# A change to a kernel

A Trainium2 kernel in raw Bass. Each change is traced through the code before it is run; then its result is given, and at the end why.

## The inputs

From the reference program:

~~~python
D_MODEL = 1024
BATCH = 1
SEQ = 256
DEPTH = 2
GDN_HEADS = 4
GDN_DK = 128
GDN_DV = 128
CONV_WIDTH = 4
GDN_CHUNK = 64
ATT_HEADS = 4
ATT_DH = 128
IDX_HEADS = 4
IDX_DH = 64
TOPK_MAX = 256
Q_BLOCK = 128
GLA_HEADS = 4
GLA_DK = D_MODEL // 2 // GLA_HEADS
GLA_DV = D_MODEL // GLA_HEADS
GLA_RANK = 16
GLA_TAU = 16.0
GLA_CHUNK = 64
N_GROUPS = 4
EXPERTS_PER_GROUP = 8
N_EXPERTS = N_GROUPS * EXPERTS_PER_GROUP
TOP_K_EXPERTS = 2
D_EXPERT = 512
MOE_BLOCK = 128
ROPE_THETA = 10000.0
EPS = 1e-6
GDN_QK = GDN_HEADS * GDN_DK
GDN_V = GDN_HEADS * GDN_DV
ATT_W = ATT_HEADS * ATT_DH
EVEN_SPLITS = [GDN_QK, GDN_QK, GDN_V, GDN_V, GDN_HEADS, GDN_HEADS,
               ATT_W, ATT_W, ATT_W, IDX_HEADS * IDX_DH, IDX_DH, IDX_HEADS]
EVEN_IN = int(sum(EVEN_SPLITS))
EVEN_MIX = GDN_V + ATT_W
ODD_SPLITS = [GLA_HEADS * GLA_DK, GLA_HEADS * GLA_DK, GLA_HEADS * GLA_DV,
              GLA_HEADS * GLA_DV, GLA_RANK]
ODD_IN = int(sum(ODD_SPLITS))
ODD_MIX = GLA_HEADS * GLA_DV
def setup_inputs(seed=0):
    out = dict(first_inputs(seed))
    for name, value in second_inputs(seed + 1).items():
        if name != "x":
            out[name + "_2"] = value
    return out
def setup_inputs(seed=0):
    import zlib
    import numpy as np
    out = dict(_drawn_inputs(seed))
    spreads = {}
    factors = {'norm_mix': 3.481,
     'norm_ffn': 2.97,
     'gdn_dt_bias': 8.0,
     'gdn_out_norm': 7.42,
     'gla_b_gate2': 4.635,
     'gla_out_norm': 8.0,
     'router_group_b': 8.0,
     'router_exp_b': 6.865,
     'hawk_norm_2': 6.181,
     'hawk_gate_a_b_2': 8.0,
     'hawk_gate_x_b_2': 8.0,
     'hawk_mem_norm_2': 8.0,
     'nsa_norm_2': 8.0,
     'nsa_pe_k_2': 8.0,
     'nsa_pe_v_2': 12.903,
     'nsa_mem_norm_2': 8.0,
     'final_norm_2': 7.961}
    for name, (base, spread) in spreads.items():
        noise = np.random.default_rng([zlib.crc32(name.encode()), seed]).standard_normal(out[name].shape)
        drawn = base * np.exp(spread * noise) if base else spread * noise
        out[name] = jnp.asarray(drawn.astype(out[name].dtype))
    for name, factor in factors.items():
        out[name] = (out[name] * factor).astype(out[name].dtype)
    return out
~~~

## The kernel

This version passes the check below. Parts that the changes do not touch are left out, as marked.

~~~python
from contextlib import ExitStack
import numpy as np
import concourse.bass as bass
from concourse import mybir
F32 = mybir.dt.float32
I32 = mybir.dt.int32
U32 = mybir.dt.uint32
ALU = mybir.AluOpType
ACT = mybir.ActivationFunctionType
AX = mybir.AxisListType
P = 128
T = 256
TT = T // P
D = 1024
KD = D // P
# ... lines 16 to 19 left out
SLOT = 4096
RING = 6
# ... lines 22 to 28 left out
FE = 512
FT = FE // P
LEVELS = 7
CAP = 32
# ... lines 33 to 38 left out
NSA_H = 16
# ... lines 40 to 103 left out
    for at, dim in ((C_INV, 128), (C_INV + 64, IDX_DH)):
# ... lines 105 to 108 left out
        self.sem, self.n, self.start = sem, 0, 0
    def up(self, k=1):
        self.n += k
        return self.sem
    def at(self, k):
        return self.start + k
class Stage:
    def __init__(self, whole, met):
        self.whole, self.met = whole, met
# ... lines 118 to 120 left out
    def __exit__(self, *error):
        together = self.met.n + 3
        def meet(engine):
            engine.drain().then_inc(self.met.up(), 1)
            engine.wait_ge(self.met.sem, together)
# ... lines 126 to 141 left out
def program(nc, A, consts, dists, out, last_stage=None):
    with ExitStack() as ctx, ExitStack() as end:
        names = {}
        def sb(stack, name, shape, dt=F32):
            names[name] = names.get(name, 0) + 1
            return stack.enter_context(nc.sbuf_tensor(name if names[name] == 1 else f"{name}_{names[name]}", shape, dt))
        def sem(name):
            return ctx.enter_context(nc.semaphore(name))
# ... lines 150 to 152 left out
        hT = sb(ctx, "hT", [P, KD, T])
# ... lines 154 to 176 left out
        def col(name, k0=0, n=None):
            table, where = (colA, COL_A) if name in COL_A else (colB, COL_B)
            at, rows = where[name]
            return table[:, at + k0:at + (rows if n is None else k0 + n)]
        vector_steps = Signal(sem("vector_steps"))
        scalar_steps = Signal(sem("scalar_steps"))
        landed = [Signal(sem(f"slot{i}_landed")) for i in range(RING)]
        chunk_used = Signal(sem("chunk_used"))
        chunks = []
        def cols_of(w, k0, nk, parts):
            width = sum(n for _, n in parts)
            dmas, at = [], 0
            for c0, n in parts:
                src = w[k0 * P:(k0 + nk) * P, c0:c0 + n].rearrange("(k p) n -> p k n", p=P)
                dmas.append((at, n, src))
                at += n
            chunks.append((nk, width, dmas))
        first = {}
# ... lines 195 to 209 stand in the diff
        def vector_chunk(layer, j):
            vector_chunks.append((len(chunks), layer, j))
            ada_chunk(layer, j)
        even_at, gla_at = [], []
        for layer in range(2):
# ... lines 215 to 270 left out
        met = Signal(sem("stage_met"))
        whole = end.enter_context(nc.Block())
        landed_at = {}
        freed = {}
        issued = [0]
        def slot(c):
            nk, width, _ = chunks[c]
            return ring[:, c % RING, 0:nk * width].rearrange("p (k n) -> p k n", k=nk)
        def whole_slot(c):
            return ring[:, c % RING, :]
        def load_chunk(sp, c):
            for at, n, src in chunks[c][2]:
                dst = whole_slot(c) if at is None else slot(c)[:, :, at:at + n]
                sp.dma_start(dst, src).then_inc(landed[c % RING].up(16), 16)
            landed_at[c] = landed[c % RING].n
        for c in range(len(chunks)):
            before = landed_at.get(c - RING, 0)
            landed_at[c] = before + 16 * len(chunks[c][2])
        def fill_ring(sp, last):
            while issued[0] < min(len(chunks), last + 1 + RING):
                c = issued[0]
                if c >= RING:
                    s, n = freed[c - RING]
                    sp.wait_ge(s, n)
# ... lines 295 to 298 left out
        def frees(c0, n):
            for j in range(n):
                freed[c0 + j] = (chunk_used.sem, chunk_used.n + j + 1)
        signals = {}
        def signal(name):
            s = signals.setdefault(name, None) or Signal(sem(name))
            signals[name] = s
            s.start = s.n
            return s
        memory_kv = sb(ctx, "gates0", [P, 2, D])
        st_first = ctx.enter_context(ExitStack())
        router_w = sb(st_first, "router_w", [P, 2, KD, GROUPS + EXPERTS])
# ... lines 311 to 316 stand in the diff
        memory_kT = {name: memory_kv[:, n, 0:512].rearrange("p (m t) -> p m t", m=2) for n, name in enumerate(("hawk", "nsa"))}
        memory_v = {name: memory_kv[:, n, 512:].rearrange("p (t d) -> p t d", t=TT) for n, name in enumerate(("hawk", "nsa"))}
        def turn_tiles(pe, src, per_bank):
            for b in range(4):
                for k in (2 * b, 2 * b + 1):
                    for t in range(TT):
                        at = (k % 2) * T + t * P
                        last = nc.tensor.transpose(bank[b][:, at:at + P], src[:, t, k * P:(k + 1) * P], ident)
# ... lines 325 to 328 left out
        def condition_products(c, dst, cond, bias=None):
# ... lines 330 to 340 left out
        def head_stage(rowsA, rowsB, cond):
            c0 = first["ada_first"]
            frees(c0, 4)
            with ExitStack() as st:
                xn = sb(st, "xn", [P, TT, D])
                stat = sb(st, "stat", [P, 3, TT])
                parts = sb(st, "mod_parts", [P, 4, 512])
# ... lines 348 to 353 left out
                with Stage(whole, met) as block:
                    @block.sync
                    def _(sp):
                        sp.dma_start(kc[:, 0:C_EARLY], consts[:, 0:C_EARLY]).then_inc(consts_in.up(16), 16)
                        for c in range(4):
                            load_chunk(sp, c)
                        sp.dma_start(kc[:, C_EARLY:], consts[:, C_EARLY:]).then_inc(consts_in.up(16), 16)
# ... lines 361 to 365 left out
                    def _(act):
# ... lines 367 to 369 left out
                        act.dma_start(ada_bias[:, 0, 0:2, :], A["ada_b"][0, 0:2 * D].rearrange("(q k p) -> p q k", p=P, k=KD)).then_inc(bias_in.up(16), 16)
# ... lines 371 to 373 left out
                        nc.scalar.activation(xn[:, 1, :], x[:, 1, :], ACT.Square, accum_out=stat[:, 0, 1:2]).then_inc(squared.up(), 1)
# ... lines 375 to 377 left out
                        nc.scalar.activation(xn[:, 1, :], x[:, 1, :], ACT.Identity, scale=stat[:, 0, 1:2]).then_inc(normed.up(), 1)
# ... lines 379 to 381 left out
                        for j in range(4):
                            act.wait_ge(chunk_used.sem, used0 + j + 1)
                            nc.scalar.copy(parts[:, j, :], bank[4 + j][:, :]).then_inc(parts_copied.up(), 1)
                        act.wait_ge(mod_ready.sem, mod_ready.at(1))
                        for k in (2, 3, 6, 7):
                            nc.scalar.activation(hT[:, k, :], bank[k // 2][:, (k % 2) * T:(k % 2 + 1) * T], ACT.Identity, bias=mod[0][:, 1, k:k + 1],
                                                 scale=mod[0][:, 0, k:k + 1])
# ... lines 389 to 465 left out
        def ada_keep(dve, n, banks):
# ... lines 467 to 475 left out
            half, shift = kind // 3, kind % 3 == 0
            row = mod[layer][:, 2 * half + (1 if shift else 0), :]
            ins = nc.vector.tensor_tensor(row, banks[0][:, 0:KD], ada_bias[:, layer, 2 * half + kind % 3, :], ALU.add)
            if not shift:
                ins.then_inc(vector_steps.up(), 1)
                dve.wait_ge(vector_steps.sem, vector_steps.n)
                gain = ffn_gain[:, layer, :] if half else col("norm_mix", 8 * layer, KD)
# ... lines 483 to 501 left out
        def norm_stage(src, gain, shift, dst, load=None, xn=None):
            with ExitStack() as st:
                strided = xn is not None
                if xn is None:
                    xn = sb(st, "xn", [P, TT, D])
# ... lines 507 to 514 left out
                with Stage(whole, met) as block:
# ... lines 516 to 538 left out
                    def _(act):
# ... lines 540 to 547 left out
                        for k in (2, 3, 6, 7):
# ... lines 549 to 553 left out
                            else:
                                nc.scalar.activation(dst[:, k, :], bank[k // 2][:, (k % 2) * T:(k % 2 + 1) * T], ACT.Identity, bias=shift[:, k:k + 1],
                                                     scale=gain[:, k:k + 1])
# ... lines 557 to 602 left out
        def project_stage(c0, plan, src, pairs=4, tensor_work=None, scalar_work=None, vector_work=None, at=None):
            at = at or [c0 + j for j in range(len(plan))]
            for j, c in enumerate(at):
                freed[c] = (chunk_used.sem, chunk_used.n + j + 1)
# ... lines 607 to 610 left out
            with Stage(whole, met) as block:
# ... lines 612 to 615 left out
                def _(pe):
                    for j, (kind, _) in enumerate(plan):
# ... lines 618 to 620 left out
                        project[kind](pe, at[j], pair[j % pairs], src).then_inc(chunk_used.up(), 1)
# ... lines 622 to 636 left out
        def to_tokens(dst, at=0, n=512, scale=1.0, src_at=0):
            return lambda pair: [(dst[:, t, at:at + n], pair[t][:, src_at:src_at + n], scale) for t in range(TT)]
        def to_channels(dst, m0, scale=1.0):
            return lambda pair: [(dst[:, m0 + 2 * b:m0 + 2 * b + 2, :], pair[b][:, :].rearrange("p (m t) -> p m t", m=2), scale)
                                 for b in range(2)]
        def out_stage(c0, parts, src, gate, after):
# ... lines 643 to 647 left out
            with ExitStack() as st:
# ... lines 649 to 654 left out
                if final:
                    row = sb(st, "final_row", [P, D])
                    row_in, stored = signal("gain_row_in"), signal("output_stored")
                    xn = sb(st, "out_squares", [P, TT, D])
                else:
                    gain, shift, dst, xn = (after[name] for name in ("gain", "shift", "dst", "xn"))
                    strided = xn is not None
                    if xn is None:
                        xn = sb(st, "xn", [P, TT, D])
                    cut = 640 if strided else 512
                def columns(t, lo, hi):
                    if not strided:
                        return xn[:, t, lo:hi], x[:, t, lo:hi]
                    return (xn[:, t, :].rearrange("p (k q) -> p q k", k=KD)[:, lo // KD:hi // KD, :],
                            x[:, t, lo:hi].rearrange("p (q k) -> p q k", k=KD))
# ... lines 670 to 675 stand in the diff
                    mem_stat, junk = sb(st, "mem_stat", [P, 3, TT]), after["junk"]
                    mem_in, mem_root, mem_inverse = signal("operands_in"), root, inverse
                with Stage(whole, met) as block:
# ... lines 679 to 684 stand in the diff
                                sp.dma_start(out[0, t * P:(t + 1) * P, :], x[:, t, :]).then_inc(stored.up(16), 16)
                            sp.wait_ge(stored.sem, stored.n)
                    @block.tensor
                    def _(pe):
                        def out_part(t, half):
                            for i, (k0, nk) in enumerate(parts):
                                c = c0 + half * len(parts) + i
# ... lines 692 to 706 left out
                        def modulation(j):
# ... lines 708 to 710 left out
                            condition_products(c0 + n + j, bank[part_banks[j]], cond, after["gates"][j]).then_inc(chunk_used.up(), 1)
# ... lines 712 to 726 left out
                    def _(dve):
                        def add(t, half):
                            if t < TT - 1:
                                dve.wait_ge(part_ready.sem, part_ready.at(half + 1))
                            else:
                                dve.wait_ge(chunk_used.sem, used0 + (half + 1) * len(parts))
                            part = bank[2 * half + t][:, :]
                            if gate is not None:
                                nc.vector.tensor_tensor(gated[:, :], part, gate[:, half * 512:(half + 1) * 512], ALU.mult).then_inc(vector_steps.up(), 1)
                                dve.wait_ge(vector_steps.sem, vector_steps.n)
                                part = gated[:, :]
                            xs = x[:, t, half * 512:(half + 1) * 512]
                            nc.vector.tensor_tensor(xs, xs, part, ALU.add).then_inc(x_added.up(), 1)
                            dve.wait_ge(x_added.sem, x_added.n)
                        def scale(t):
# ... lines 742 to 752 left out
                            else:
                                to, of = columns(t, 0, cut)
                                nc.vector.tensor_scalar(to, of, stat[:, t, 2:3], None, ALU.mult).then_inc(normed.up(), 1)
                        def keep(t):
                            for k in (0, 1, 4, 5):
                                dve.wait_ge(turned.sem, turned.at(4 * t + k // 2 + 1))
                                to = dst[:, k, t * P:(t + 1) * P]
# ... lines 760 to 777 left out
                    def _(act):
# ... lines 779 to 782 left out
                        def scale(t):
                            act.wait_ge(summed.sem, summed.at(t + 1))
                            nc.scalar.activation(stat[:, t, 3:4], stat[:, t, 2:3], ACT.Sqrt, scale=1.0 / D, bias=EPS).then_inc(root.up(), 1)
                            if not final:
                                act.wait_ge(inverse.sem, inverse.at(early + t + 1))
                                to, of = columns(t, cut, D)
                                nc.scalar.activation(to, of, ACT.Identity, scale=stat[:, t, 2:3]).then_inc(normed.up(), 1)
                        def keep(t):
                            for k in (2, 3, 6, 7):
                                act.wait_ge(turned.sem, turned.at(4 * t + k // 2 + 1))
                                to = dst[:, k, t * P:(t + 1) * P]
# ... lines 794 to 820 left out
        def even_mixer(mixed, rowsA, rowsB, cond, acc):
            with ExitStack() as st:
# ... lines 823 to 828 left out
                with ExitStack() as st_att:
# ... lines 830 to 834 left out
                    with ExitStack() as st_raw:
# ... lines 836 to 838 left out
                        room = raw[:, :, :].rearrange("p m t -> p (m t)")
# ... lines 840 to 960 left out
        def sparse_attention(mixed, qr, kr, ir, vb, small, qb, kb, cond, acc, conv, gdn_gates, rn, vec):
            scale = float(P) ** -0.5
            with ExitStack() as st:
# ... lines 964 to 971 left out
                with Stage(whole, met) as block:
# ... lines 973 to 985 left out
                    def _(pe):
                        tiles = [qr[:, :, h, :] for h in range(H)] + [kr[:, :, h, :] for h in range(H)]
                        tiles += [ir[:, :, 2 * m:2 * m + 2, :] for m in range(3)]
                        for n, tile in enumerate(tiles):
                            for t in range(TT):
                                at = (n % 2) * T + t * P
                                src = tile[:, t] if n < 8 else tile[:, t].rearrange("p h d -> p (h d)")
# ... lines 993 to 997 left out
                c0 = first["ada_second"]
                frees(c0, 4)
                used0 = chunk_used.n
                parts = acc[:, :, :, :].rearrange("p a b n -> p (a b) n")
# ... lines 1002 to 1392 left out
        def routing_stage(layer, st, gate_free, routes, parts, gate_halves, mem, plainT, first_sort):
            gains, slots, row, most, spot, late_w, weight = routes
            xn, own_rows, find_members, sort_into, member_ready, sorted_out, rows_copied = first_sort
# ... lines 1396 to 1399 left out
            index = sb(st, "index", [P, TT, 2, 8], U32)
# ... lines 1401 to 1415 left out
            with Stage(whole, met) as block:
# ... lines 1417 to 1484 left out
                def _(dve):
# ... lines 1486 to 1554 left out
                    nc.vector.tensor_scalar(rowf[:, :, :], rowf[:, :, :], -1.0, None, ALU.add).then_inc(vector_steps.up(), 1)
                    dve.wait_ge(vector_steps.sem, vector_steps.n)
                    nc.vector.tensor_copy(row[:, :, :], rowf[:, :, :]).then_inc(vector_steps.up(), 1)
# ... lines 1558 to 1564 stand in the diff
                return signal(f"{name}{layer}")
            with ExitStack() as st:
                gains = sb(st, "route_gains", [P, TT, 2])
# ... lines 1568 to 1572 left out
                weight_rows = sb(st, "weight_rows", [EXPERTS, T])
                hid_free = layer_signal("hidden_free")
# ... lines 1575 to 1583 stand in the diff
                quarters = [slice(h * CAP, (h + 1) * CAP) for h in range(NQ)]
                member_ready, sorted_out, rows_copied = layer_signal("member_ready"), layer_signal("tokens_sorted"), layer_signal("own_rows_copied")
                def find_members(e, q):
                    shape = [P, TT, CAP]
# ... lines 1588 to 1632 left out
                y_stored = gate_in
                start = met.n
# ... lines 1635 to 1653 stand in the diff
                chunk_used.n += len(bounds)
                values_ready, memory_kept, memory_scaled = signal("memory_values_ready"), signal("memory_kept"), signal("memory_scaled")
# ... lines 1656 to 1662 stand in the diff
                        pe.wait_ge(memory_kept.sem, memory_kept.at(2 * n))
                    for t in range(TT):
                        for k in range(KD):
                            last = nc.tensor.matmul(value_bank[:, t * T:(t + 1) * T], of[:, k, t * P:(t + 1) * P], w[:, k, 256:512],
                                                    start=(k == 0), stop=(k == KD - 1))
                    last.then_inc(values_ready.sem, 1)
                    for m in range(2):
                        for k in range(KD):
                            last = nc.tensor.matmul(key_bank[:, m * T:(m + 1) * T], w[:, k, m * P:(m + 1) * P], of[:, k, :],
                                                    start=(k == 0), stop=(k == KD - 1))
# ... lines 1673 to 1679 stand in the diff
                    act.wait_ge(values_ready.sem, values_ready.at(n + 1))
# ... lines 1681 to 1686 stand in the diff
                    if layer:
                        dve.wait_ge(final_row_in.sem, final_row_in.n)
                        dve.wait_ge(x_added.sem, x_added.at(TT))
                        for t in range(TT):
                            nc.vector.tensor_tensor(unscaled_rows[t], x[:, t, :], final_row, ALU.mult).then_inc(row_scaled.up(), 1)
# ... lines 1692 to 1695 left out
                    nc.vector.tensor_scalar(sums[:, 0, :], sums[:, 0, :], EPS * D, None, ALU.add).then_inc(squares.up(), 1)
# ... lines 1697 to 1714 left out
                def norm_scalar(act):
# ... lines 1716 to 1723 left out
                    nc.scalar.activation(roots[:, 0:1 + layer, :], total_sums[:, 0:1 + layer, :], ACT.Sqrt, scale=1.0 / D).then_inc(root.up(), 1)
                    act.wait_ge(inverse.sem, inverse.at(1))
                    nc.scalar.activation(turned_rows[1], unscaled_rows[1], ACT.Identity, scale=roots[:, layer, 1:2]).then_inc(normed.up(), 1)
                    for k in (2, 3, 6, 7):
# ... lines 1728 to 1730 left out
                        else:
                            nc.scalar.activation(hT[:, k, :], turned_bank(k), ACT.Identity, bias=next_shift[:, k:k + 1], scale=next_gain[:, k:k + 1])
                with Stage(whole, met) as block:
                    @block.sync
                    def _(sp):
                        fill_ring(sp, chunk_of(EXPERTS - 1, 2))
                    @block.gpsimd
# ... lines 1738 to 1744 stand in the diff
                            flat_rows = gate_rows[layer].rearrange("e t -> (e t)")
                            with pool.Fori(0, PAIRS - 1) as i:
                                for q in range(2):
                                    e = 2 * i + q
                                    pool.wait_ge(hid_free.sem, hid_free.start + 2 + FT * (e + 1))
                                    pool.dma_start(gate_b[:, q, :], flat_rows[bass.ds((e + 2) * T, T)].partition_broadcast(P))\
                                        .then_inc(gate_in[q].sem, 16)
                        with pool.Else():
                            pool.wait_ge(signals["expert_rows_cleared"].sem, signals["expert_rows_cleared"].n)
                            spots = expert_out.rearrange("r (h n) -> (r h) n", h=NQ)
                            for e in range(EXPERTS - 2):
                                pool.wait_ge(y_copied.sem, e + 1)
                                pool.indirect_dma_start(spots, bass.IndirectOffsetOnAxis(ap=spot[:, e:e + 1], axis=0), own_y[:, e % 2, :], None,
                                                        bounds_check=NQ * EXPERTS * CAP - 1, oob_is_err=False).then_inc(y_stored[e % 2].sem, 16)
                            for q in range(2):
                                pool.wait_ge(y_stored[q].sem, 16 * (PAIRS - 1))
                            for t in range(TT):
                                for n in range(2):
                                    pool.indirect_dma_start(taken[:, t, n, :], None, expert_out,
                                                            bass.IndirectOffsetOnAxis(ap=row[:, t, n:n + 1], axis=0)).then_inc(taken_in[t].sem, 16)
# ... lines 1765 to 1771 stand in the diff
                            def turn_tokens(e):
                                pe.wait_ge(rows_copied.sem, e + 1)
# ... lines 1774 to 1794 left out
                            def two_experts(pair, i, peeled, closing=False):
                                for q in range(2):
# ... lines 1797 to 1801 left out
                                    if closing and q == 1:
# ... lines 1803 to 1806 left out
                                        products(bank[3], q, w3).then_inc(hid_ready.sem, FT)
                                    else:
                                        sort_tokens(e + 1, 1 - q)
                                        weights_in(pe, pair, i, q, 1)
                                        products(bank[3], q, w3).then_inc(hid_ready.sem, FT)
# ... lines 1812 to 1836 left out
                            for a, b in spans(1, PAIRS - 1):
                                if a in after_pair:
                                    memory_products(pe, a, bank[0], bank[7])
                                    pe.wait_ge(memory_kept.sem, memory_kept.at(2 * bounds.index(a) + 2))
# ... lines 1841 to 1846 left out
                        with pe.Else():
# ... lines 1848 to 1855 left out
                            def all_tokens(pair, i):
                                for q in range(2):
                                    e = 2 * i + q
                                    w1, w3, w2 = weights(pair, q)
                                    for part in range(2):
                                        weights_in(pe, pair, i, q, part)
                                    for f in range(FT):
                                        pe.wait_ge(hid_free.sem, hid_free.start + FT * e + f + 1)
                                        for w, b in ((w1, f % 2), (w3, 2 + f % 2)):
                                            for k in range(KD):
                                                last = nc.tensor.matmul(bank[b][:, 0:T], w[:, k, f::FT], hT[:, k, :],
                                                                        start=(k == 0), stop=(k == KD - 1))
                                            if w is w1 and f == FT - 1:
                                                last.then_inc(up_ready.sem, 1)
                                        last.then_inc(hid_ready.sem, 1)
                                    weights_in(pe, pair, i, q, 2)
                                    for f in range(FT):
                                        pe.wait_ge(hid_free.sem, hid_free.start + 2 + FT * e + f + 1)
                                        for t in range(TT):
                                            for half in range(2):
                                                last = nc.tensor.matmul(y[t][half][:, :], hid[:, f, t * P:(t + 1) * P],
# ... lines 1877 to 1883 stand in the diff
                                with pe.Fori(a, b) as i:
                                    all_tokens(a, i)
# ... lines 1886 to 1890 left out
                        hid_ready.n += FT * EXPERTS
                        y_done.n += EXPERTS
                        pe.wait_ge(normed.sem, normed.at(TT))
                        turn_tiles(pe, taken[:, :, 1, :], tiles_turned)
                    @block.scalar
                    def _(act):
# ... lines 1897 to 1903 stand in the diff
                            def all_tokens(i):
                                for q in range(2):
                                    for f in range(FT):
                                        u = FT * (2 * i + q) + f
# ... lines 1908 to 1915 stand in the diff
                                with act.Fori(a, b) as i:
                                    all_tokens(i)
                        with act.Else():
# ... lines 1919 to 1921 left out
                            def copy_up(e):
                                act.wait_ge(up_ready.sem, e + 1)
                                nc.scalar.copy(own_up.rearrange("p (f s) -> p f s", f=FT), bank[2][:, :].rearrange("p (s f) -> p f s", f=FT)).then_inc(up_copied.sem, 1)
# ... lines 1925 to 1927 left out
                            for h in range(NQ):
                                rows = slice(h * CAP, (h + 1) * CAP)
                                ins = nc.scalar.copy(gate_h[rows, :], gates[rows, 1, h * QC:(h + 1) * QC])
                            ins.then_inc(gate_ready.sem, 1)
                            def two_experts(i):
                                for q in range(2):
                                    e = 2 * i + q
                                    copy_up(e)
# ... lines 1936 to 1943 stand in the diff
                                with act.Fori(a, b) as i:
                                    two_experts(i)
# ... lines 1946 to 1952 left out
                        nc.scalar.activation(unused, ones[:, 0:1], ACT.Sqrt)
                        norm_scalar(act)
# ... lines 1955 to 1961 stand in the diff
                            with dve.Fori(0, PAIRS) as i:
                                for q in range(2):
                                    dve.wait_ge(gate_in[q].sem, 16 * (i + 1))
                                    for f in range(FT):
                                        u = FT * (2 * i + q) + f
# ... lines 1967 to 1973 left out
                            for t in range(TT):
                                for half in range(2):
                                    cols = slice(half * 512, (half + 1) * 512)
                                    nc.vector.tensor_tensor(taken[:, t, 0, cols], y[t][half][:, :], gates[:, 1, cols], ALU.mult).then_inc(sum_steps.up(), 1)
                            dve.wait_ge(sum_steps.sem, sum_steps.n)
                            nc.vector.tensor_tensor(x[:, :, :], x[:, :, :], taken[:, :, 0, :], ALU.add).then_inc(x_added.sem, TT)
                        with dve.Else():
                            def own_tokens(e, q):
# ... lines 1982 to 1985 left out
                                nc.vector.tensor_tensor(own[:, q], bank[1][:, 0:QC].rearrange("p (c h s) -> p c h s", c=KD // NQ, h=NQ),
                                                        tile_columns(gain), ALU.mult).then_inc(own_scaled.sem, 1)
                                dve.wait_ge(own_scaled.sem, e + 1)
                                nc.vector.tensor_tensor(own[:, q], own[:, q], tile_columns(shift), ALU.add).then_inc(own_ready.sem, 1)
# ... lines 1990 to 1995 left out
                            def two_experts(i, peeled, closing=False):
                                for q in range(2):
# ... lines 1998 to 2004 left out
                                    dve.wait_ge(hid_ready.sem, FT * (e + 1))
                                    nc.vector.tensor_copy(own_side.rearrange("p (f s) -> p f s", f=FT), bank[3][:, :].rearrange("p (s f) -> p f s", f=FT)).then_inc(side_copied.sem, 1)
# ... lines 2007 to 2036 left out
        def gla_mixer(mixed):
# ... lines 2038 to 2043 left out
            with ExitStack() as st:
# ... lines 2045 to 2073 left out
                with Stage(whole, met) as block:
# ... lines 2075 to 2078 left out
                    def _(pe):
# ... lines 2080 to 2146 left out
                        after = {0: (0,), 1: (1,), 2: (2, 3), 3: (4, 5), 4: (6, 7)}
# ... lines 2148 to 2291 left out
        def attention_stage(units, depth=2):
            n = len(units)
            with ExitStack() as st:
# ... lines 2295 to 2312 left out
                with Stage(whole, met) as block:
# ... lines 2314 to 2341 left out
                    def _(dve):
                        for u in range(n + 4):
                            if u < n:
# ... lines 2345 to 2354 left out
                                for a, b in groups(units[u]):
                                    nk = units[u]["segs"][a][2]
# ... lines 2357 to 2365 left out
                                    nc.vector.tensor_tensor(stat[:, w % 3, 0:m, 2], stat[:, w % 3, 0:m, 2], units[w]["gates"],
                                                            ALU.mult).then_inc(vector_steps.up(), 1)
# ... lines 2368 to 2524 left out
        def hawk_layer():
            G = len(DIL)
            with ExitStack() as st:
                yT = sb(st, "hawk_yT", [P, 14, T])
                with ExitStack() as st_a:
                    qT = sb(st_a, "dil_qT", [P, G * H, T])
                    kT = sb(st_a, "dil_kT", [P, G * H, T])
                    room = sb(st_a, "dil_v_gates", [P, TT * G * 512 + H * T])
# ... lines 2533 to 2574 left out
        def nsa_layer():
            G = 2
            KV = 2 * G
            with ExitStack() as st:
# ... lines 2579 to 2599 left out
                gates = sb(st, "nsa_gates", [P, TT, 3 * NSA_H])
# ... lines 2601 to 2622 left out
                def rows_and_gates(dve, evacuated):
# ... lines 2624 to 2626 left out
                    for i, name in enumerate(("nsa_pe_k_2", "nsa_pe_v_2")):
                        for g in range(G):
                            src = pairT[:, 2 * i + g, :]
# ... lines 2630 to 2777 left out
                                step(nc.vector.tensor_tensor(w, w, units[u]["gates"], ALU.mult))
# ... lines 2779 to 2849 left out
        def compress(rows, w2k, w2v, cmp_kT, cmp_v):
            c0 = first["nsa_phi"]
            frees(c0, 2)
            used0 = chunk_used.n
            G, STEPS = 2, CMP_BLOCK // 2
# ... lines 2855 to 2906 left out
        with ExitStack() as st:
# ... lines 2908 to 2913 left out
            turn_stage(mixed, hT)
        for layer in range(2):
            with ExitStack() as st:
                if layer:
                    with ExitStack() as st_m:
                        mixed = sb(st_m, "mixed", [P, TT, D])
                        gla_mixer(mixed)
# ... lines 2921 to 2935 stand in the diff
        nsa_layer()
_INS = ['x', 'c', 'positions', 'ada_w', 'ada_b', 'norm_mix', 'norm_ffn', 'even_w_in', 'gdn_conv_w', 'gdn_a_log', 'gdn_dt_bias', 'gdn_out_norm',
        'even_w_out', 'gla_w_in', 'gla_w_gate2', 'gla_b_gate2', 'gla_out_norm', 'gla_w_out', 'router_group_w', 'router_group_b', 'router_exp_w',
        'router_exp_b', 'exp_w1', 'exp_w3', 'exp_w2', 'final_norm', 'mem_2', 'hawk_norm_2', 'hawk_w_in_2', 'hawk_conv_w_2', 'hawk_conv_b_2',
# ... lines 2940 to 2959 left out
~~~

## The check

Each version is built for the chip and then run in the instruction-level simulator with its race detector on. The run must end, and the outputs must be finite and agree with the reference within bounds. A version can fail by a data race, a semaphore race, a deadlock, NaN or inf, wrong values, a read of memory that it has not written, or a refusal by the build. The simulator fills memory that was never written with NaN and refuses most reads of bytes that still belong to an earlier tile.

## Change 1, to the kernel above

~~~diff
--- before.py
+++ after.py
@@ -195,15 +195,20 @@
         def group(name):
             first[name] = len(chunks)
         memory_at = ({}, {4: "hawk", 11: "nsa"})
+        spare_parts = ((4, 5), (5,))
+        def expert_part(layer, e, part):
+            nk, width = ((KD, FE), (KD, FE), (FT, D))[part]
+            return nk, width, A[("exp_w1", "exp_w3", "exp_w2")[part]][layer, e].rearrange("(p k) n -> p (k n)", p=P)
         def experts(layer):
             for e in range(EXPERTS):
                 if e % 2 == 0 and e // 2 in memory_at[layer]:
                     name = memory_at[layer][e // 2]
                     group(f"{name}_mem")
                     cols_of(A[f"{name}_w_mem_kv_2"][0], 0, KD, [(0, 512)])
-                chunks.append((KD, FE, [(None, None, A["exp_w1"][layer, e].rearrange("(p k) n -> p (k n)", p=P))]))
-                chunks.append((KD, FE, [(None, None, A["exp_w3"][layer, e].rearrange("(p k) n -> p (k n)", p=P))]))
-                chunks.append((FT, D, [(None, None, A["exp_w2"][layer, e].rearrange("(p k) n -> p (k n)", p=P))]))
+                for part in range(3):
+                    if 3 * e + part not in spare_parts[layer]:
+                        nk, width, src = expert_part(layer, e, part)
+                        chunks.append((nk, width, [(None, None, src)]))
         def ada_chunk(layer, j):
             cols_of(A["ada_w"][layer], 0, KD, [(512 * j, 512)])
         vector_chunks = []
@@ -311,6 +316,7 @@
         router_b = sb(st_first, "router_b", [1, 2, GROUPS + EXPERTS])
         router_in, bias_in = signal("router_in"), signal("ada_bias_in")
         consts_in, tables_in = signal("consts_in"), signal("tables_in")
+        spare_in = signal("spare_slots_landed")
         gates = [memory_kv, sb(st_first, "gates1", [P, 2, D])]
         mod = [sb(st_first, f"mod{layer}", [P, 4, KD]) for layer in range(2)]
         cond = sb(st_first, "cond", [P, KD, 32])
@@ -670,6 +676,8 @@
                 def turned_tile(t, k):
                     at = (k % 2) * T + t * P
                     return bank[4 + k // 2][:, at:at + P]
+                spare_loads = after.get("spare_loads", ())
+                before = met.n
                 mem = after.get("mem")
                 early = 0 if mem is None else 1
                 if mem is not None:
@@ -679,6 +687,10 @@
                     @block.sync
                     def _(sp):
                         fill_ring(sp, c0 + n + more - 1)
+                        if spare_loads:
+                            sp.wait_ge(met.sem, before)
+                        for to, of in spare_loads:
+                            sp.dma_start(to, of).then_inc(spare_in.up(16), 16)
                         if final:
                             for t in range(TT):
                                 sp.wait_ge(normed.sem, normed.at(2 * t + 2))
@@ -1558,7 +1570,7 @@
                     dve.wait_ge(vector_steps.sem, vector_steps.n)
                     nc.vector.memset(stat[:, :, 7], 0.0).then_inc(gate_free.up(), 1)
                     nc.vector.memset(best[:, 0, 0, 0:1], 0.0).then_inc(gate_free.up(), 1)
-        def experts_stage(layer, gates, xn, gain, shift, parts, gate_halves, taken, mem, final_row, final_row_in, next_gain, next_shift):
+        def experts_stage(layer, gates, xn, gain, shift, parts, gate_halves, taken, mem, room, spare, final_row, final_row_in, next_gain, next_shift):
             c0 = first[f"experts{layer}"]
             PAIRS = EXPERTS // 2
             def layer_signal(name):
@@ -1575,9 +1587,8 @@
                 after_pair = memory_at[layer]
                 bounds = sorted(after_pair)
                 plainT, lastT = (taken[:, t, :, :].rearrange("p n d -> p (n d)").rearrange("p (k t) -> p k t", t=T) for t in range(TT))
-                scaledT = {"hawk": mem[:, :, :].rearrange("p t d -> p (t d)").rearrange("p (k t) -> p k t", t=T), "nsa": lastT} if mem is not None else {}
+                scaledT = lastT
                 weight = sb(st, "expert_weight", [P, TT, 2, EXPERTS])
-                room = sb(st, "hidden_room", [P, 3072])
                 member = sb(st, "member", [P, 2, TT, CAP])
                 QC = D // NQ
                 own_rows = room[:, 0:QC]
@@ -1635,19 +1646,33 @@
                 frees_from = [(up_ready, lambda e: e + 1), (hid_ready, lambda e: hid_ready.start + FT * (e + 1)),
                               (y_done, lambda e: y_done.start + e + 1)]
                 def chunk_of(e, part):
-                    return c0 + 3 * e + part + sum(e >= 2 * pair for pair in bounds)
+                    n = 3 * e + part
+                    return c0 + n - sum(m < n for m in spare_parts[layer]) + sum(e >= 2 * pair for pair in bounds)
                 def spans(first_pair, last_pair):
                     edges = [first_pair, *bounds, last_pair]
                     return list(zip(edges[:-1], edges[1:]))
                 def weights(pair, q):
-                    return [slot(chunk_of(2 * pair + q, part)) for part in range(3)]
+                    found = []
+                    for part in range(3):
+                        n = 3 * (2 * pair + q) + part
+                        if n in spare_parts[layer]:
+                            nk = expert_part(layer, n // 3, part)[0]
+                            found.append(spare[spare_parts[layer].index(n)].rearrange("p (k n) -> p k n", k=nk))
+                        else:
+                            found.append(slot(chunk_of(n // 3, part)))
+                    return found
                 def weights_in(pe, pair, i, q, part):
+                    n = 3 * (2 * pair + q) + part
+                    if n in spare_parts[layer]:
+                        pe.wait_ge(spare_in.sem, spare_in.at(16 * (len(spare_parts[0]) * layer + spare_parts[layer].index(n) + 1)))
+                        return
                     c = chunk_of(2 * pair + q, part)
                     pe.wait_ge(landed[c % RING].sem, landed_at[c] - 16 * pair + 16 * i)
                 for e in range(EXPERTS):
                     for part in range(3):
                         signalled, n = frees_from[part]
-                        freed[chunk_of(e, part)] = (signalled.sem, n(e))
+                        if 3 * e + part not in spare_parts[layer]:
+                            freed[chunk_of(e, part)] = (signalled.sem, n(e))
                 used0 = chunk_used.n
                 for n, pair in enumerate(bounds):
                     freed[first[f"{after_pair[pair]}_mem"]] = (chunk_used.sem, used0 + n + 1)
@@ -1656,7 +1681,7 @@
                 def memory_products(pe, pair, value_bank, key_bank):
                     n, name = bounds.index(pair), after_pair[pair]
                     c = first[f"{name}_mem"]
-                    w, of = slot(c), scaledT[name]
+                    w, of = slot(c), scaledT
                     pe.wait_ge(memory_scaled.sem, memory_scaled.at(n + 1))
                     arrived(pe, c)
                     if n:
@@ -1673,7 +1698,7 @@
                     last.then_inc(chunk_used.sem, 1)
                 def scale_memory(act, name):
                     for k in range(KD):
-                        ins = nc.scalar.activation(scaledT[name][:, k, :], plainT[:, k, :], ACT.Copy, scale=col(f"{name}_mem_norm_2", k, 1))
+                        ins = nc.scalar.activation(scaledT[:, k, :], plainT[:, k, :], ACT.Copy, scale=col(f"{name}_mem_norm_2", k, 1))
                     ins.then_inc(memory_scaled.sem, 1)
                 def keep_memory(act, pair, value_bank, key_bank):
                     n, name = bounds.index(pair), after_pair[pair]
@@ -1681,6 +1706,8 @@
                     nc.scalar.copy(memory_v[name].rearrange("p t d -> p (t d)"), value_bank[:, :]).then_inc(memory_kept.sem, 1)
                     act.wait_ge(chunk_used.sem, used0 + n + 1)
                     nc.scalar.copy(memory_kT[name].rearrange("p m t -> p (m t)"), key_bank[:, :]).then_inc(memory_kept.sem, 1)
+                    if n + 1 < len(bounds):
+                        scale_memory(act, after_pair[bounds[n + 1]])
                 def turned_bank(k):
                     return bank[k // 2][:, (k % 2) * T:(k % 2 + 1) * T]
                 def norm_vector(dve):
@@ -1738,7 +1765,7 @@
                     def _(pool):
                         pool.wait_ge(met.sem, start)
                         fullest = pool.value_load(most[0:1, 0:1], min_val=0, max_val=T)
-                        with pool.If(fullest > CAP):
+                        with pool.If(fullest > 8):
                             pool.wait_ge(weight_rows_stored.sem, 16)
                             for q in range(2):
                                 pool.dma_start(gate_b[:, q, :], gate_rows[layer, q].partition_broadcast(P)).then_inc(gate_in[q].up(16), 16)
@@ -1765,7 +1792,7 @@
                     @block.tensor
                     def _(pe):
                         fullest = pe.value_load(most[0:1, 0:1], min_val=0, max_val=T)
-                        with pe.If(fullest <= CAP):
+                        with pe.If(fullest <= 8):
                             def sort_tokens(e, q):
                                 pe.wait_ge(member_ready.sem, e + 1)
                                 sort_into(bank[0], q).then_inc(sorted_out.sem, 1)
@@ -1877,7 +1904,8 @@
                                                                         w2[:, f, half * 512:(half + 1) * 512], start=False, stop=False,
                                                                         skip_group_check=True)
                                     last.then_inc(y_done.sem, 1)
-                            for a, b in spans(0, PAIRS):
+                            all_tokens(0, 0)
+                            for a, b in spans(1, PAIRS):
                                 if a in after_pair:
                                     memory_products(pe, a, bank[0], bank[1])
                                     pe.wait_ge(memory_kept.sem, memory_kept.at(2 * bounds.index(a) + 2))
@@ -1897,7 +1925,7 @@
                         if layer:
                             act.dma_start(final_row, A["final_norm"].partition_broadcast(P)).then_inc(final_row_in.up(16), 16)
                         fullest = act.value_load(most[0:1, 0:1], min_val=0, max_val=T)
-                        with act.If(fullest > CAP):
+                        with act.If(fullest > 8):
                             act.wait_ge(weight_rows_ready.sem, 1)
                             act.dma_start(gate_rows[layer], weight_rows[:, :]).then_inc(weight_rows_stored.sem, 16)
                             act.wait_ge(weight_rows_stored.sem, 16)
@@ -1908,8 +1936,8 @@
                                         act.wait_ge(hid_ready.sem, hid_ready.start + u + 1)
                                         act.wait_ge(hid_free.sem, hid_free.start + u + 1)
                                         nc.scalar.activation(act_h[:, f % 2, :], bank[f % 2][:, 0:T], ACT.Silu).then_inc(silu_done.sem, 1)
-                            for name in after_pair.values():
-                                scale_memory(act, name)
+                            if after_pair:
+                                scale_memory(act, after_pair[bounds[0]])
                             for a, b in spans(0, PAIRS):
                                 if a in after_pair:
                                     keep_memory(act, a, bank[0], bank[1])
@@ -1936,8 +1964,8 @@
                                     copy_rows(e + 1)
                                     silu_up(e)
                             two_experts(0)
-                            for name in after_pair.values():
-                                scale_memory(act, name)
+                            if after_pair:
+                                scale_memory(act, after_pair[bounds[0]])
                             for a, b in spans(1, PAIRS - 1):
                                 if a in after_pair:
                                     keep_memory(act, a, bank[0], bank[7])
@@ -1955,7 +1983,7 @@
                     @block.vector
                     def _(dve):
                         fullest = dve.value_load(most[0:1, 0:1], min_val=0, max_val=T)
-                        with dve.If(fullest > CAP):
+                        with dve.If(fullest > 8):
                             dve.wait_ge(weights_turned.sem, 1)
                             nc.vector.tensor_copy(weight_rows[:, :], bank[6][0:EXPERTS, 0:T]).then_inc(weight_rows_ready.sem, 1)
                             nc.vector.memset(zero[:, :], 0.0).then_inc(zeroed.sem, 1)
@@ -2921,15 +2949,20 @@
                         turn_stage(mixed, hT)
                 parts = sb(st, "gate_parts", [P, 4, 512])
                 taken = sb(st, "taken_rows", [P, TT, 2, D])
-                mem = sb(st, "mem", [P, TT, D]) if layer else None
                 late_gates = ([gates[0][:, 1, :], gates[1][:, 0, :]], [gates[1][:, 1, :]])[layer]
                 gate_halves = [gate[:, half * 512:(half + 1) * 512] for gate in late_gates for half in range(2)]
                 xn = sb(st, "xn_kept", [P, TT, D])
+                room = sb(st, "hidden_room", [P, 3072])
+                mem = room[:, 1024:3072].rearrange("p (t d) -> p t d", t=TT) if layer else None
+                spare = [sb(st, "spare_slot", [P, SLOT])[:, :]]
+                if not layer:
+                    spare.insert(0, taken[:, :, :, :].rearrange("p t n d -> p (t n d)"))
+                spare_loads = [(to, expert_part(layer, n // 3, n % 3)[2]) for to, n in zip(spare, spare_parts[layer])]
                 final_row, final_row_in = parts[:, 2:4, :].rearrange("p a n -> p (a n)"), signal("gain_row_in")
                 out_stage(first[("even_out", "gla_out")[layer]], [(0, KD)], hT, gates[layer][:, 0, :],
-                          {"gain": mod[layer][:, 2, :], "shift": mod[layer][:, 3, :], "dst": hT, "xn": xn, "gates": gate_halves, "mem": mem, "junk": taken})
+                          {"gain": mod[layer][:, 2, :], "shift": mod[layer][:, 3, :], "dst": hT, "xn": xn, "gates": gate_halves, "mem": mem, "junk": taken, "spare_loads": spare_loads})
                 next_gain, next_shift = (col("hawk_norm_2"), None) if layer else (mod[1][:, 0, :], mod[1][:, 1, :])
-                experts_stage(layer, gates[layer], xn, mod[layer][:, 2, :], mod[layer][:, 3, :], parts, gate_halves, taken, mem, final_row, final_row_in,
+                experts_stage(layer, gates[layer], xn, mod[layer][:, 2, :], mod[layer][:, 3, :], parts, gate_halves, taken, mem, room, spare, final_row, final_row_in,
                               next_gain, next_shift)
         st_first.close()
         hawk_layer()
~~~

### Trace

1. The hunks, in order.
- Chunk list: `spare_parts = ((4, 5), (5,))`; those expert parts leave `chunks`.
- New semaphore `spare_in`.
- `out_stage`: `spare_loads`, `before = met.n`; SP waits on `met.sem`, then issues the spare DMAs.
- `experts_stage` receives `room` and `spare`; `scaledT = lastT` for both names; `room` is no longer allocated here.
- `chunk_of`, `weights`, `weights_in`, `freed` skip the spare parts.
- `memory_products` and `scale_memory` use the single `scaledT`; `keep_memory` scales the next memory.
- `CAP` becomes 8 in the `If` of pool, PE, ACT and DVE.
- PE dense branch: `all_tokens(0, 0)` is peeled, spans start at 1.
- ACT, both branches: only the first memory is scaled ahead.
- Layer loop: `room` [P, 3072], `mem = room[:, 1024:3072]`, `spare_slot` [P, 4096], `taken` as spare 0 of layer 0.

2. Which branch runs? With T = 256 and two experts a token, 512 assignments fall on 32 experts, a mean of 16. If `most` holds the largest count per expert, as `fullest` and `max_val=T` indicate, it is at least 16, above 8. Its writer is in left-out lines. All four engines test the same threshold: pool, ACT, DVE with `> 8`, PE with `<= 8` and its `Else`. The dense path is forced on both layers, so the change exercises it on purpose.

3. Does `chunk_of` match the new list? Layer 0, `bounds` empty: n = 0..3 map to c0..c0+3; n = 6 gives c0+6-2 = c0+4; n = 95 gives c0+93, the last of 94 chunks. Layer 1: n = 6 gives c0+5; the hawk chunk precedes e = 8, at c0+24-1 = c0+23, and `chunk_of(8, 0)` = c0+24-1+1 = c0+24. The nsa chunk sits at c0+66-1+1 = c0+66, `chunk_of(22, 0)` = c0+66-1+2 = c0+67. The indices agree.

4. Do the hardware loops hit the right slots? From n = 6 on, a pair is six consecutive chunks, equal to RING, so inside a span the slot of (q, part) is fixed and its `landed` count rises by 16 per pair, as `landed_at[c] - 16 * pair + 16 * i` assumes. Pair 0 holds four chunks (layer 0) or five (layer 1) and breaks that pattern; `all_tokens(0, 0)` takes it out of the loop. Spans are (1,16) for layer 0 and (1,4), (4,11), (11,16) for layer 1, covering pairs 1 to 15. ACT's `spans(0, PAIRS)` uses only counters, and the total of `hid_ready` increments stays FT x 32.

5. Can the shifted ring deadlock? Layer 0: chunk c0+6 (n = 8, w2 of expert 2) waits for c0, freed by `up_ready` 1. Chunk c0+9 (n = 11, expert 3) waits for c0+3, w1 of expert 1, `up_ready` 2. Layer 1: c0+23 waits for c0+17 (n = 18, w1 of expert 6). `chunk_of(9, 2)` = c0+29 waits for c0+23, freed by `chunk_used` in `memory_products` before pair 4. Every chunk waits on one consumed earlier in PE order. No cycle.

6. Are the `spare_in` values right? `signal("spare_slots_landed")` is called once, so `start` = 0. Layer 0 adds 16 twice, layer 1 once: totals 16, 32, 48. The waits are 16 x (0+0+1) = 16 for n = 4, 32 for n = 5, and 16 x (2+0+1) = 48 for layer 1. The counts match.

7. Does the wait at 16 name one DMA? In layer 0 SP issues
`for to, of in spare_loads: sp.dma_start(to, of).then_inc(spare_in.up(16), 16)`
twice with no wait between: w3 of expert 1 into `taken`, w2 into `spare_slot`, 2 MiB each. The Trainium skill, "DMA: Bandwidth & Descriptors", states that each DMA engine adds its own 1, that completion is not first-in first-out per issuing engine, and that two DMAs in flight on one semaphore can fill each other's count. PE then executes `pe.wait_ge(spare_in.sem, 16)` in `weights_in(pe, 0, 0, 1, 1)`. Taken alone, 16 can come from either transfer or from a mix.

8. Is anything ordering the two increments before that wait? The `Stage` exit does `engine.drain().then_inc(self.met.up(), 1)` with `together = self.met.n + 3`: three engines meet, and a drain concerns the engine, not transfers issued from SP. The later ring loads signal `landed[...]`. The same page says a semaphore write is strongly ordered after earlier writes of that DMA engine, so on the chip a later 128-partition chunk could imply both spares landed. Chunk c0+3 (n = 3) is waited for just before. Whether it was issued after the spares: `fill_ring(sp, c0 + n + more - 1)` runs RING chunks ahead of the stage's last chunk, before the spare loads, so chunks up to six past the gate chunks are issued first if the expert chunks follow directly; the group order is in left-out lines. On the printed lines no wait on `spare_in` reaches 32 before the wait at 16. The wait can be met by different increments, and it is executed on every schedule of layer 0.

9. Is the spare load ordered against earlier users of its bytes? `taken` and `spare_slot` lie over space freed by the mixer pools. `before = met.n` is read ahead of the `Stage`, and `sp.wait_ge(met.sem, before)` holds SP until every engine has drained the previous stage. That closes it. `junk = after["junk"]` is bound under `if mem is not None`, false in layer 0, so `taken` gets no junk write beside the DMA there. `taken` flattened is 2 x 2 x 1024 = 4096 elements, matching KD x FE.

10. Who overwrites `taken` after PE reads it as w3? DVE writes `taken[:, t, 0, cols]` after its `Fori` over all pairs, whose waits follow `hid_ready`, raised by the last w3 matmul. The exact waits are left out. `plainT` in `taken` concerns layer 1, where the spare is `spare_slot` alone. `routing_stage` receives `plainT`; its use in layer 0 is not printed.

11. Does one `scaledT` serve both memories? ACT scales hawk into `lastT`; PE waits `memory_scaled.at(1)`. In `keep_memory`, `act.wait_ge(chunk_used.sem, used0 + n + 1)` follows the last key matmul, and matmuls complete in program order according to the Trainium skill, "PSUM — Partial Sum Buffer". Only then is nsa scaled, and PE waits `memory_scaled.at(2)` before pair 11. Ordered both ways.

12. `mem` inside `room`: columns 1024 to 3071 give 2048 = TT x D. `out_stage` loads it after the meet, and `routing_stage` turns it into `plainT`; `own_rows` is `room[:, 0:256]`, outside it. Other views of `room` are in left-out lines, and the dense users start in a later stage. Space: `spare_slot` adds 16 KiB, `mem` returns 8 KiB in layer 1, `room` lives earlier; the total cannot be formed.

13. Weighing. Indices, ring order and memory scaling close. The one fault on the printed lines is the wait at 16 on `spare_in` with two unordered DMAs behind it, reached at expert 1 of layer 0. A data race on `taken` by the w3 matmul would follow it, after the wait. Less likely are a space refusal or a latent fault of the forced dense path. The forecast is a semaphore race at that wait.

Verdict before the run: it fails with a semaphore race (chance of passing: 30 in 100).

### Result

The version failed with a semaphore race.

~~~text
SemaphoreRace: PE (I-3010) waits for semaphore $114 spare_slots_landed >= 16, which can be met by SP (I-1735) (incremented it to 16) and also by SP (I-1736) (incremented it to 32): on hardware the wait may pass after either.
~~~

## Trying a fix

Steps 7 and 8 found it: PE (I-3010) waits for 16 on $114 `spare_slots_landed`, while SP's two unordered layer 0 loads, I-1735 and I-1736, raise it to 16 and 32. The wait must count both loads: 32 in layer 0, 48 in layer 1.

~~~diff
--- before.py
+++ after.py
@@ -1665,5 +1665,5 @@
                     n = 3 * (2 * pair + q) + part
                     if n in spare_parts[layer]:
-                        pe.wait_ge(spare_in.sem, spare_in.at(16 * (len(spare_parts[0]) * layer + spare_parts[layer].index(n) + 1)))
+                        pe.wait_ge(spare_in.sem, spare_in.at(16 * sum(len(found) for found in spare_parts[:layer + 1])))
                         return
                     c = chunk_of(2 * pair + q, part)
~~~

Both layer 0 waits now ask for 32, which needs both complete transfers. The layer 1 load follows them through the stage meetings, and its wait stays at 48. No semaphore, slot or byte is added, and neither spare load depends on expert work, so no cycle arises. The remaining risk is a race or a wrong value later in the dense branch, which the reported fault may have hidden. Chance of passing: 76 in 100.

The patched version passed the check.

The run confirms that no detectable race or wrong value remained behind the fault; the patched version was not run on a chip. The patch cures it with more order than needed: the wait for w3 of expert 1 now also needs w2, which gives up that overlap. "The wait must count both loads" is too strong: a separate semaphore per load, at `spare_in` and its `then_inc`, would do and keep the overlap.

## Why change 1 failed

The rule comes from the Trainium skill, "DMA: Bandwidth & Descriptors": each DMA engine posts its own +1 and completion is not first-in first-out per issuing engine, so, where nothing else orders the transfers or shows the counted ones landed, a count below the total of the transfers in flight names no buffer. Before the change these weights were ring chunks, each signalled on its slot's `landed`, and `fill_ring` waits on `freed[c - RING]` before reusing a slot.

The skill page records stale reads from this pattern on trn2; whether an earlier `landed` wait happens to cover both transfers here depends on left-out lines (not run).

The trace in hindsight. Steps 7 and 8 decided it, and they hold. Step 9's "every engine" is too wide, since the printed `together` counts three engines. Step 2 rested on the unprinted writer of `most`; step 8 on the unprinted chunk group order and the left-out part of the `Stage` exit; steps 10 and 12 on left-out waits and views of `room`. The build accepted the space, which settles that doubt of step 13. The patched version changes the value of only one executed `spare_in` wait, from 16 to 32, so in the simulator the forced dense path, the shifted ring and the single `scaledT` hold with it, and no race on `taken` is reported.

To carry over. When a change adds DMAs that increment one semaphore, check each wait value below the running total: an increment that the wait does not count is safe when it is ordered after the wait, or after the increments that the wait counts. If it is ordered after neither, and no earlier wait covers the counted DMAs, the wait does not name a buffer. Then, for instance, each buffer gets its own semaphore, or the wait counts that DMA too, or the DMA is issued only after the counted increments have arrived.
